# A change to a kernel

A Trainium2 kernel in raw Bass. Each change is traced through the code before it is run; then its result is given, and at the end why.

## The inputs

From the reference program:

~~~python
D_MODEL = 1024
BATCH = 1
SEQ = 256
DEPTH = 1
CONV_DIM = 512
CONV_WIDTH = 3
NSA_HEADS = 8
NSA_KV_GROUPS = 2
NSA_HPG = NSA_HEADS // NSA_KV_GROUPS
NSA_HEAD_DIM = 64
NSA_DIM = NSA_HEADS * NSA_HEAD_DIM
CMP_LEN = 32
CMP_STRIDE = 16
CMP_HIDDEN = 256
SLC_LEN = 64
SLC_TOPN = 8
SLC_FORCE_BONUS = 1e6
WINDOW = 512
NSA_QBLOCK = 64
GDN_HEADS = 4
GDN_HEAD_DIM = 128
GDN_DIM = GDN_HEADS * GDN_HEAD_DIM
GDN_CONV = 4
GDN_CHUNK = 64
N_BRANCH = 3
BRANCH_DIM = 512
IN_SPLITS = (3 * CONV_DIM, NSA_DIM, 6 * NSA_KV_GROUPS * NSA_HEAD_DIM, 3 * NSA_HEADS, 3 * GDN_DIM, GDN_DIM, GDN_HEADS, GDN_HEADS)
D_IN = 3 * CONV_DIM + NSA_DIM + 6 * NSA_KV_GROUPS * NSA_HEAD_DIM + 3 * NSA_HEADS + 4 * GDN_DIM + 2 * GDN_HEADS
MOE_GROUPS = 4
EXPERTS_PER_GROUP = 8
N_EXPERTS = MOE_GROUPS * EXPERTS_PER_GROUP
TOPK_IN_GROUP = 2
EXPERT_FF = 512
MOE_BLOCK = 256
RMS_EPS = 1e-6
NEG_INF = -1e30
DEPTH_2 = 2
CHUNK = 64
Q_BLOCK = 128
N_MIXERS = 2
EPS = 1e-6
MLA_HEADS = 16
MLA_NOPE = 64
def setup_inputs(seed=0):
    out = dict(first_inputs(seed))
    for name, value in second_inputs(seed + 1).items():
        if name != "x":
            out[name + "_2"] = value
    return out
def setup_inputs(seed=0):
    import zlib
    import numpy as np
    out = dict(_drawn_inputs(seed))
    spreads = {}
    factors = {'nsa_qk_gain': 6.034,
     'cmp_pe': 8.0,
     'gdn_out_gain': 4.513,
     'b_gate': 8.0,
     'b_router_group': 5.425,
     'b_router_expert': 4.423,
     'mla_q_norm_2': 8.0,
     'mla_kv_norm_2': 4.15,
     'ssm_conv_b_2': 15.08,
     'ssm_d_2': 10.47,
     'ssm_norm_2': 3.048}
    for name, (base, spread) in spreads.items():
        noise = np.random.default_rng([zlib.crc32(name.encode()), seed]).standard_normal(out[name].shape)
        drawn = base * np.exp(spread * noise) if base else spread * noise
        out[name] = __import__('jax').numpy.asarray(drawn.astype(out[name].dtype))
    for name, factor in factors.items():
        out[name] = (out[name] * factor).astype(out[name].dtype)
    return out
~~~

## The kernel

This version passes the check below. Parts that the changes do not touch are left out, as marked.

~~~python
import math
from contextlib import ExitStack, nullcontext
import concourse.bass as bass
import numpy as np
from concourse import mybir
F32 = mybir.dt.float32
F32R = mybir.dt.float32r
U32 = mybir.dt.uint32
I32 = mybir.dt.int32
ALU = mybir.AluOpType
MUL, ADD, SUB, MIN, MAX = ALU.mult, ALU.add, ALU.subtract, ALU.min, ALU.max
ACT = mybir.ActivationFunctionType
AX = mybir.AxisListType
P = 128
T = 256
NT = T // P
D = 1024
KD = D // P
UNIT = 4096
SLOTS = 4
PARTS, PART = 4, 1024
EPS = 1e-6
BIG = 1e30
class Signal:
    def __init__(self, sem):
        self.sem, self.n, self.now, self.table, self.total = sem, 0, {}, None, 1
# ... lines 27 to 31 left out
    def of(self, *name):
        return self.sem, 1 if self.table is None else self.table[name]
    def last(self):
        return self.sem, self.n
    def end(self):
        return self.sem, self.total
    def restart(self):
        self.table, self.total, self.now, self.n = self.now, self.n, {}, 0
# ... lines 40 to 44 left out
class Banks:
    def __init__(self, pairs):
        self.pairs, self.table, self.emptied = pairs, None, None
# ... lines 48 to 50 left out
        self.table, self.emptied = self.place, self.now
        self.place, self.now = {}, {}
        self.turn, self.holds, self.held = 0, [None] * 4, set()
    def take(self, p, *use):
# ... lines 55 to 58 left out
        if self.holds[b] is not None and self.table is not None:
# ... lines 60 to 67 left out
    def of(self, *use):
        return self.pairs[self.table[use] if self.table else 0]
    def empty(self, signal, *use):
        self.now.setdefault(use, []).append(signal.last())
class Ring:
    def __init__(self, tensor, semaphore, name):
        self.tensor = tensor
        self.slot_loaded = [semaphore(f"{name}_slot{n}_loaded") for n in range(SLOTS)]
        self.units, self.emptied, self.now, self.next = [], None, {}, 0
    def restart(self):
        self.emptied, self.now, self.next = self.now, {}, 0
    def add(self, src, columns):
        self.units.append((src, columns))
        return len(self.units) - 1
    def load(self, e, upto, expert=None):
        while self.next < upto:
            u = self.next
            src, columns = self.units[u][0](expert), self.units[u][1]
            if u >= SLOTS and self.emptied is not None:
# ... lines 87 to 98 left out
class Split:
    def __init__(self, ring, hi, lo, semaphore, name):
        self.ring, self.hi_t, self.lo_t = ring, hi, lo
        self.hi_made, self.lo_made, self.used = (Signal(semaphore(f"{name}_{s}")) for s in ("hi_made", "lo_made", "multiplied"))
        self.parts, self.first, self.count = [], {}, {}
# ... lines 104 to 108 left out
    def add(self, unit, views):
        self.first[unit], self.count[unit] = len(self.parts), len(views)
        for n, view in enumerate(views):
            self.parts.append((unit, view, n == 0, n == len(views) - 1))
    def end(self, unit):
        return self.first[unit] + self.count[unit]
    def buffers(self, n, shape):
        return [t[:, n % PARTS, 0:shape[1] * shape[2]].rearrange("p (k n) -> p k n", k=shape[1])
                for t in (self.hi_t, self.lo_t)]
    def make_hi(self, a, upto):
        while self.hi_n < upto:
            n = self.hi_n
            unit, view, first, _ = self.parts[n]
            src = view(self.ring.slot(unit))
            if first:
                a.wait_ge(*self.ring.loaded(unit))
            if n >= PARTS:
                a.wait_ge(self.used.sem, n - PARTS + 1)
            a.copy(self.buffers(n, src.shape)[0], src).then_inc(*self.hi_made.up())
            self.hi_n += 1
    def make_lo(self, v, upto):
        while self.lo_n < upto:
            n = self.lo_n
            unit, view, _, last = self.parts[n]
            src = view(self.ring.slot(unit))
            hi, lo = self.buffers(n, src.shape)
            v.wait_ge(self.hi_made.sem, n + 1)
            v.tensor_tensor(lo, src, hi.bitcast(F32), SUB).then_inc(*self.lo_made.up())
            if last:
                self.ring.empty(self.lo_made, unit)
            self.lo_n += 1
# ... lines 140 to 143 left out
    def multiplied(self, unit):
        return self.used.sem, self.end(unit)
# ... lines 146 to 160 left out
def finished(e, *stages):
    for st in stages:
        for s in st.signals:
            if s.total:
                e.wait_ge(*s.end())
def product(p, o, terms):
    for n, (l, r) in enumerate(terms):
        ins = p.matmul(o, l, r, start=n == 0, stop=n == len(terms) - 1)
    return ins
def split_product(p, o, l, r, start, stop):
    p.matmul(o, l[0], r[0], start=start, stop=False)
    p.matmul(o, l[1], r[0], start=False, stop=False)
    return p.matmul(o, l[0], r[1], start=False, stop=stop)
def rows(w, k0=0, k1=None):
    return w.rearrange("(k p) n -> p k n", p=P)[:, k0:k1, :]
# ... lines 176 to 178 left out
def tiles(pair, *index):
    return [t[(slice(None),) + index] for t in pair]
# ... lines 181 to 186 left out
def feature_parts(n_tiles=4):
    return [lambda slot, f=f: slot[:, 0:KD * n_tiles * P].rearrange("p (k n) -> p k n", k=KD)[:, :, f * P:(f + 1) * P]
            for f in range(n_tiles)]
def row_parts(n, kt=KD):
# ... lines 191 to 197 left out
class Moe:
    def __init__(self, name, n_exp, F, three):
        self.name, self.n_exp, self.F, self.three = name, n_exp, F, three
        self.chunks = [min(512, F - c0) for c0 in range(0, F, 512)]
        self.n_k = F // P
class Run:
    def __init__(self, moe, st, banks, ring, split, b):
        self.moe, self.st, self.banks, self.ring, self.split, self.b = moe, st, banks, ring, split, b
        self.units, self.three = {}, split is not None
    def multiplied(self, u):
        if self.three and u in self.split.first:
            return self.split.multiplied(u)
        return self.st.pe.of("unit", u)
def block(nc, A, out):
# ... lines 212 to 214 left out
    def sb(name, shape, dt=F32, where=None):
        return (where or ctx).enter_context(nc.sbuf_tensor(name, shape, dt))
    names = ("start", "mix", "gdn", "nsa", "merge", "proj", "moe1", "moe1_over", "mla", "ffn", "ssm", "ssm_out", "moe2",
             "moe2_over", "last")
    S = {name: Stage(name, semaphore) for name in names}
# ... lines 220 to 230 left out
    w_hi, w_lo = sb("w_hi", [P, PARTS, PART], F32R), sb("w_lo", [P, PARTS, PART], F32R)
    split = Split(ring, w_hi, w_lo, semaphore, "w")
# ... lines 233 to 237 left out
    hT = sb("hT", [P, KD, T])
    cols = sb("cols", [P, 4 * P])
    w_thin = sb("w_thin", [P, KD, 64])
    w_rout = sb("w_rout", [P, KD, 44])
    b_rout = sb("b_rout", [P, 36])
    cmp_w2 = sb("cmp_w2", [P, 2, 2, 64])
    gains = sb("gains", [P, 4, 64])
    gdn_ab = sb("gdn_ab", [P, 8])
# ... lines 246 to 251 stand in the diff
    staged_rows, where = [], {}
    for g, group in enumerate(((("norm_mix", 8), ("norm_ffn", 8), ("norm_g_2", 32), ("conv_a_w", 12), ("gdn_conv_w", 48),
# ... lines 254 to 270 left out
    h_mix = [sb(f"h_mix_{n}", [P, KD, T], F32R, where=mix) for n in ("hi", "lo")]
# ... lines 272 to 298 left out
    kb, Z = (hT[:, 4 * n:4 * n + 4, :].rearrange("p k t -> p (k t)").rearrange("p (n c) -> p n c", n=8) for n in range(2))
# ... lines 300 to 311 left out
    nqT = hT[0:64, :, :]
# ... lines 313 to 335 left out
    ys_ = [sb(f"ys_{n}", [P, 3, 4, T], F32R, where=mg) for n in ("hi", "lo")]
# ... lines 337 to 339 left out
    def moe_tensors(M, xn, where):
        t, n = M.name, M.n_exp
        M.xn = xn
        M.best, M.index = sb("best" + t, [P, NT, 8], where=where), sb("index" + t, [P, NT, 8], U32, where=where)
        M.idx, M.wts = sb("idx" + t, [P, NT, 8], where=where), sb("wts" + t, [P, NT, 4], where=where)
        M.gate, M.one = sb("gate" + t, [P, NT, n], where=where), sb("one" + t, [P, NT, n], where=where)
# ... lines 346 to 359 stand in the diff
    xn_ffn, ss_ffn = sb("xn_ffn", [P, NT, D], where=fe), sb("ss_ffn", [P, NT], where=fe)
    logits = sb("logits", [P, NT, 36], where=fe)
# ... lines 362 to 371 left out
    fgain = sb("fgain", [P, 2, KD])
# ... lines 373 to 376 left out
    oT = [sb(f"oT_{n}", [P, KD, T], F32R, where=mo) for n in ("hi", "lo")]
    ga_mla = sb("ga_mla", [P, NT, 512], where=mo)
    mo.close()
    pos_i = sb("pos_i", [NT, P], I32, where=ml)
# ... lines 381 to 390 left out
    h_mla = [sb(f"h_mla_{n}", [P, KD, T], F32R, where=mh) for n in ("hi", "lo")]
    xn_mla, ss_mla = sb("xn_mla", [P, NT, D], where=mh), sb("ss_mla", [P, NT], where=mh)
    spread0 = sb("spread0", [P, 2, 8, P], where=mh)
# ... lines 394 to 397 left out
    mqT = hT[0:96, :, :].rearrange("p (b h) t -> p b h t", b=2)
# ... lines 399 to 406 left out
    h_ff = [sb(f"h_f_{n}", [P, KD, T], F32R, where=ff) for n in ("hi", "lo")]
# ... lines 408 to 410 left out
    mid_ff = [sb(f"midf_{n}", [P, 22, T], F32R, where=ff) for n in ("hi", "lo")]
# ... lines 412 to 417 left out
    zTt = [sb(f"zT_{n}", [P, 16, T], F32R, where=so) for n in ("hi", "lo")]
# ... lines 419 to 432 left out
    h_ssm = [sb(f"h_ssm_{n}", [P, KD, T], F32R, where=si) for n in ("hi", "lo")]
# ... lines 434 to 440 left out
    Mt += [hT[:, k:k + 2, :].rearrange("p k t -> p (k t)")[:, 0:3 * P] for k in (4, 6)]
    y_ssm = hT[:, 0:4, :].rearrange("p k t -> p (k t)").rearrange("p (t n) -> p t n", t=NT)
# ... lines 443 to 476 left out
    def expert_units(run, i, gate, up, down):
        M = run.moe
# ... lines 479 to 491 stand in the diff
    for e in range(32):
        expert_units(run1, e, *(lambda _, w=w, e=e: A[w][0][e] for w in ("w_expert_gate", "w_expert_up", "w_expert_down")))
    units_moe1 = len(ring.units)
# ... lines 495 to 502 left out
    for c, nf in enumerate(ff_chunks):
        columns_unit(("ff", 0, c), A["ffn_w_gate_2"][0], 512 * c, nf * P, feature_parts(nf))
        columns_unit(("ff", 1, c), A["ffn_w_up_2"][0], 512 * c, nf * P, feature_parts(nf))
    for c, nf in enumerate(ff_chunks):
        columns_unit(("ff", 2, c), A["ffn_w_down_2"][0][512 * c:512 * c + nf * P, :], 0, D, row_parts(D, nf))
# ... lines 508 to 516 left out
    split_ends = (split.end(unit["out", 1]), split.end(unit["ssm_out", 3]), len(split.parts))
# ... lines 518 to 532 left out
    def norm_dve(v, st, xn, ss, gain, shift, h):
# ... lines 534 to 536 left out
        for k4 in (0, 4):
            v.wait_ge(*st.pe.of("hT", k4))
            ps = banks.of(st.name, "hT", k4)
            for k in range(4):
                src = ps[:, k * T:(k + 1) * T]
                if shift is None:
                    ins = v.tensor_scalar(hT[:, k4 + k, :], src, gain(k4 + k), None, MUL)
                else:
                    ins = v.tensor_scalar(hT[:, k4 + k, :], src, gain(k4 + k), shift(k4 + k), MUL, ADD)
                ins.then_inc(*st.dve.up("hT", k4))
            banks.empty(st.dve, st.name, "hT", k4)
            if h is not None:
                v.wait_ge(*st.act.of("h_hi", k4))
                v.tensor_tensor(h[1][:, k4:k4 + 4, :], hT[:, k4:k4 + 4, :], h[0][:, k4:k4 + 4, :].bitcast(F32),
                                SUB).then_inc(*st.dve.up("h", k4))
    def norm_pe(p, st, xn):
        p.wait_ge(*st.dve.of("xn"))
        for k4 in (0, 4):
            ps = banks.take(p, st.name, "hT", k4)
# ... lines 556 to 559 left out
            ins.then_inc(*st.pe.up("hT", k4))
    def norm_split_act(a, st, h):
        for k4 in (0, 4):
            a.wait_ge(*st.dve.of("hT", k4))
            a.copy(h[0][:, k4:k4 + 4, :], hT[:, k4:k4 + 4, :]).then_inc(*st.act.up("h_hi", k4))
    def by_feature_pe(p, u, h, n_tiles=4):
        ps = banks.take(p, "unit", u)
        for f in range(n_tiles):
            n = split.first[u] + f
            hi, lo = split.take(p, n)
            for k in range(KD):
                ins = split_product(p, ps[:, f * T:(f + 1) * T], (hi[:, k, :], lo[:, k, :]), tiles(h, k), k == 0, k == KD - 1)
            ins.then_inc(*split.used.up())
    def by_token_pe(p, u, h, outs, first=0, kt=KD, more=None):
        k0 = first
        for n in range(split.first[u], split.end(u)):
            hi, lo = split.take(p, n)
            kn = hi.shape[1]
            for half, out_ in enumerate(outs):
                for t in range(NT):
                    w = out_[t].shape[-1]
                    for k in range(kn):
                        last = k0 + k == kt - 1
                        ins = split_product(p, out_[t], tiles(h, k0 + k, slice(t * P, (t + 1) * P)),
                                            tuple(b[:, k, half * w:half * w + w] for b in (hi, lo)),
                                            k0 + k == 0, last and more is None)
                    if last and more is not None:
                        ins = more(out_[t])
            k0 += kn
# ... lines 589 to 620 left out
    def start_act(a):
# ... lines 622 to 643 left out
        a.wait_ge(*small.end())
# ... lines 645 to 655 left out
    def start_pe(p):
        st = S["start"]
        p.wait_ge(*consts.of("ident"))
        p.wait_ge(*small.end())
        ps = banks.take(p, "start", "cols")
# ... lines 661 to 663 left out
    def start_dve(v):
        st = S["start"]
        v.wait_ge(*small.end())
        v.wait_ge(*consts.of("ident"))
        v.wait_ge(*st.pe.of("cols"))
        ps = banks.of("start", "cols")
# ... lines 670 to 674 left out
        st = S["mix"]
# ... lines 676 to 683 left out
        st = S["mix"]
# ... lines 685 to 716 left out
        st = S["mix"]
# ... lines 718 to 728 left out
        ps = banks.of("unit", u).rearrange("p (f t) -> p f t", f=4)
# ... lines 730 to 746 left out
        st = S["mix"]
# ... lines 748 to 766 left out
        st = S["gdn"]
        e = st.pe
        finished(p, S["mix"])
        ps = banks.take(p, "thin")
# ... lines 771 to 781 left out
        ps = banks.take(p, "sums")
        product(p, ps[:, 0:8], [(upper[:, :], g8)])
        product(p, ps[:, 8:16], [(ones[:, :], g8)]).then_inc(*e.up("sums"))
        ps = banks.take(p, "rows")
# ... lines 786 to 789 left out
        ps = banks.take(p, "kk")
# ... lines 791 to 793 left out
        ps = banks.take(p, "kq")
# ... lines 795 to 798 left out
        ps = banks.take(p, "LT")
        transposes(p, ps, [L[:, n, :] for n in range(8)]).then_inc(*e.up("LT"))
        ps = banks.take(p, "k")
        transposes(p, ps, [kT(n % 4, n // 4) for n in range(8)]).then_inc(*e.up("k"))
        ps = banks.take(p, "v")
        transposes(p, ps, [qkvT[:, 8 + n % 4, (n // 4) * P:(n // 4 + 1) * P] for n in range(8)]).then_inc(*e.up("v"))
        p.wait_ge(*st.dve.of("XT", 0))
        ps = banks.take(p, "X")
# ... lines 807 to 827 left out
        ps = banks.take(p, "U")
# ... lines 829 to 831 left out
        ps = banks.take(p, "WT")
# ... lines 833 to 836 left out
        ps = banks.take(p, "ST")
# ... lines 838 to 841 left out
        ps = banks.take(p, "WS")
# ... lines 843 to 848 left out
        ps = banks.take(p, "AU")
# ... lines 850 to 853 left out
        ps = banks.take(p, "oT")
        transposes(p, ps, [X[:, n, :] for n in range(8)]).then_inc(*e.up("oT"))
    def gdn_act(a):
        st = S["gdn"]
# ... lines 858 to 899 left out
        st = S["gdn"]
# ... lines 901 to 933 left out
        ps = eight(banks.of("k"))
# ... lines 935 to 970 left out
        st = S["gdn"]
# ... lines 972 to 978 left out
    def attention_pe(p, st, s, pT, jobs, prepare=None):
# ... lines 980 to 1004 left out
    def attention_act(a, st, s, pT, mx, den, scale, jobs, prepare=None):
# ... lines 1006 to 1026 left out
    def attention_dve(v, st, s, mx, den, scale, jobs, score, finish, prepare=None):
# ... lines 1028 to 1078 left out
        st = S["nsa"]
# ... lines 1080 to 1088 left out
        ps = banks.take(p, "nkT")
# ... lines 1090 to 1092 left out
        ps = banks.take(p, "kcT")
# ... lines 1094 to 1104 left out
        ps = banks.take(p, "h1T")
        transposes(p, ps, [h1[:, j, P * c:P * c + P] for j in range(2) for c in range(2)]).then_inc(*e.up("h1T"))
        p.wait_ge(*st.act.of("h1T"))
        ps = banks.take(p, "kc")
# ... lines 1109 to 1111 left out
        ps = banks.take(p, "kcT2")
# ... lines 1113 to 1118 left out
        ps = banks.take(p, "ynT")
        transposes(p, ps, [yn[:, t, f * P:(f + 1) * P] for f in range(4) for t in range(NT)]).then_inc(*e.up("ynT"))
    def nsa_act(a):
        st = S["nsa"]
# ... lines 1123 to 1131 left out
        for k0, n in ((0, 8), (8, 2), (10, 2)):
            a.wait_ge(*st.dve.of("squares", k0))
# ... lines 1134 to 1161 left out
        ps = banks.of("kcT2")
# ... lines 1163 to 1170 left out
    def nsa_norm_dve(v, buf, c0, n, gain, scale, k0):
        st = S["nsa"]
# ... lines 1173 to 1179 left out
        v.wait_ge(*st.act.of("rn", k0))
# ... lines 1181 to 1203 left out
    def nsa_dve(v):
        st = S["nsa"]
        d = st.dve
        cap = split_ends[0]
        for n in range(3):
            split.make_lo(v, min(split.end(unit["nsa", n]) + PARTS, cap))
# ... lines 1210 to 1237 left out
    def merge_pe(p):
        st = S["merge"]
        for r in range(3):
            p.wait_ge(*st.dve.of("ys", r))
            pairs = [banks.take(p, "branch", r, half) for half in range(2)]
            by_token_pe(p, unit["branch", r], tiles(ys_, r),
# ... lines 1244 to 1249 left out
    def merge_act(a):
        st = S["merge"]
        cap = split_ends[0]
# ... lines 1253 to 1255 left out
        for r in range(3):
            for half in range(2):
                u = unit["gate", r, half]
                split.make_hi(a, min(split.end(u) + PARTS, cap))
# ... lines 1260 to 1264 left out
    def merge_dve(v):
        st = S["merge"]
        d = st.dve
        cap = split_ends[0]
# ... lines 1269 to 1271 left out
        for r in range(3):
            for half in range(2):
                u = unit["gate", r, half]
                split.make_lo(v, min(split.end(u) + PARTS, cap))
# ... lines 1276 to 1296 left out
    def turned_dve(v, st, dst, n_f):
        for f0 in range(0, n_f, 4):
            hi, lo = (t[:, f0:f0 + 4, :].rearrange("p f t -> p (f t)") for t in dst)
            v.wait_ge(*st.act.of("turned", f0))
            v.tensor_tensor(lo, banks.of(st.name, "turned", f0), hi.bitcast(F32), SUB).then_inc(*st.dve.up("turned"))
            banks.empty(st.dve, st.name, "turned", f0)
    def proj_pe(p):
        st = S["proj"]
        finished(p, S["merge"])
        turned_pe(p, st, merged, KD)
# ... lines 1307 to 1311 left out
    def proj_act(a):
        st = S["proj"]
        finished(a, S["merge"])
        turned_act(a, st, mT, KD)
        split.make_hi(a, split_ends[0])
    def proj_dve(v):
        st = S["proj"]
        turned_dve(v, st, mT, KD)
        for half in range(2):
            u = unit["out", half]
            split.make_lo(v, split_ends[0])
# ... lines 1323 to 1354 left out
        ps = banks.take(p, st.name, "places")
# ... lines 1356 to 1358 left out
    def places_dve(v, st, M):
# ... lines 1360 to 1363 left out
        ps = banks.of(st.name, "places")
# ... lines 1365 to 1369 left out
        v.tensor_copy(M.tf[:, 0:1], M.rank[:, n - 1:n]).then_inc(*d.up())
        settle(v, v.tensor_tensor(M.over[:, :], M.over[:, :], M.slots[0:1, 0, 0:n], MUL), d)
        for k in range(MOST_OVER):
            settle(v, v.tensor_scalar(M.num[:, :], M.rank[:, :], float(k + 1), None, ALU.is_equal), d)
            settle(v, v.tensor_tensor(M.num[:, :], M.num[:, :], M.over[:, :], MUL), d)
            settle(v, v.tensor_reduce(M.tf[:, k + 1:k + 2], M.num[:, :], AX.X, MAX), d)
        settle(v, v.tensor_copy(M.tab[:, :], M.tf[:, :]), d, "table")
    def before(run, i, ch):
        n = len(run.moe.chunks)
# ... lines 1379 to 1382 left out
        return None
    def last_up(run, i):
# ... lines 1385 to 1396 stand in the diff
        ps = run.banks.take(p, st.name, "xg", i)
        for k in range(KD):
            ins = product(p, ps[:, k * P:(k + 1) * P], [(M.xn[:, t, k * P:(k + 1) * P], M.sel[:, t, :]) for t in range(NT)])
        ins.then_inc(*st.pe.up("gathered", i))
    def scatter_pe(p, run, i):
        M, st = run.moe, run.st
        p.wait_ge(*st.act.of("y", i))
        for t in range(NT):
            ps = run.banks.take(p, st.name, "scatter", i, t)
            for half in range(2):
                ins = product(p, ps[:, half * 512:(half + 1) * 512],
                              [(M.selgT[:, t * P:(t + 1) * P], M.ysb[:, half * 512:(half + 1) * 512])])
            ins.then_inc(*st.pe.up("scattered", i, t))
    def mid_pe(p, run, i, ch):
        M, st = run.moe, run.st
        p.wait_ge(*st.dve.of("mid", i, ch))
        ps = run.banks.take(p, st.name, "mid", i, ch)
        for f in range(M.chunks[ch] // P):
            ins = p.transpose(ps[:, f * P:(f + 1) * P], M.mid[:, ch % 2, f * P:(f + 1) * P], ident[:, :])
        ins.then_inc(*st.pe.up("mid", i, ch))
    def expert_pe(p, run, i, after_gate, after_up, before_down):
        M, st = run.moe, run.st
        for ch, n in enumerate(M.chunks):
            ps = run.banks.take(p, st.name, "gu", i, ch)
            for g in range(2):
                u, o = run.units[i, g, ch], ps[:, g * 512:g * 512 + n]
                if run.three and u in run.split.first:
                    p.wait_ge(*st.dve.of("xg_split", i))
                    for part in range(4):
                        w = run.split.take(p, run.split.first[u] + part)
                        for k in range(2):
                            ins = split_product(p, o, tiles(M.xg_split, 2 * part + k), tiles(w, k),
                                                part + k == 0, part == 3 and k == 1)
                        ins.then_inc(*run.split.used.up())
                else:
                    p.wait_ge(*st.dve.of("xg", i))
                    p.wait_ge(*run.ring.loaded(u))
                    w = run.ring.slot(u)[:, 0:KD * n].rearrange("p (k n) -> p k n", k=KD)
                    product(p, o, [(M.xg[:, k, :], w[:, k, :]) for k in range(KD)]).then_inc(*st.pe.up("unit", u))
# ... lines 1436 to 1442 left out
        mid_pe(p, run, i, len(M.chunks) - 1)
        before_down()
        p.wait_ge(*st.dve.of("selg", i))
        ps = run.banks.take(p, st.name, "selgT", i)
# ... lines 1447 to 1454 stand in the diff
            kn = min(4, M.n_k - k0)
            if run.three and u in run.split.first:
                for k in range(kn):
# ... lines 1458 to 1465 stand in the diff
                w = run.ring.slot(u)[:, 0:kn * D].rearrange("p (k n) -> p k n", k=kn)
                for k in range(kn):
                    for half in range(2):
                        cut = slice(half * 512, (half + 1) * 512)
# ... lines 1470 to 1483 stand in the diff
            a.wait_ge(*st.dve.of("xg", i))
            a.copy(M.xg_split[0][:, :, :], M.xg[:, :, :]).then_inc(*st.act.up("xg_hi", i))
    def mid_act(a, run, i, ch):
        M, st = run.moe, run.st
        nf = M.chunks[ch] // P
        ps = run.banks.of(st.name, "mid", i, ch)[:, 0:nf * P]
# ... lines 1490 to 1497 stand in the diff
            run.banks.empty(st.act, st.name, "mid", i, ch)
# ... lines 1499 to 1512 stand in the diff
        if i:
            a.wait_ge(*st.pe.of("scattered", i - 1, 1))
# ... lines 1515 to 1521 stand in the diff
    def select_dve(v, run, i, e):
        M, st = run.moe, run.st
# ... lines 1524 to 1527 left out
    def gather_dve(v, run, i):
        M, st = run.moe, run.st
# ... lines 1530 to 1533 left out
        v.tensor_tensor(M.xg[:, :, :], eight(run.banks.of(st.name, "xg", i)), M.gain8.unsqueeze(2).to_broadcast([P, KD, P]),
                        MUL).then_inc(*d.up("xg", i))
        run.banks.empty(d, st.name, "xg", i)
        if M.shift8 is not None:
            v.wait_ge(*d.last())
            v.tensor_tensor(M.xg[:, :, :], M.xg[:, :, :], M.shift8.unsqueeze(2).to_broadcast([P, KD, P]), ADD).then_inc(*d.up("xg", i))
        if run.three:
            v.wait_ge(*st.act.of("xg_hi", i))
            v.tensor_tensor(M.xg_split[1][:, :, :], M.xg[:, :, :], M.xg_split[0][:, :, :].bitcast(F32), SUB).then_inc(*d.up("xg_split", i))
    def scatter_dve(v, run, i):
        M, st = run.moe, run.st
        for t in range(NT):
            v.wait_ge(*st.pe.of("scattered", i, t))
            if i:
                v.wait_ge(*st.dve.of("acc", i - 1, t))
            v.tensor_tensor(M.acc[:, t, :], M.acc[:, t, :], run.banks.of(st.name, "scatter", i, t), ADD).then_inc(*st.dve.up("acc", i, t))
# ... lines 1550 to 1559 stand in the diff
    def expert_dve(v, run, i, e, after_gate, after_up, before_down):
        M, st = run.moe, run.st
        d = st.dve
        if i:
            v.wait_ge(*st.pe.of("selgT", i - 1))
        for t in range(NT):
# ... lines 1566 to 1577 stand in the diff
                v.wait_ge(*st.pe.of("mid", *before(run, i, ch)))
            v.tensor_tensor(M.mid[:, ch % 2, 0:n], M.sil[:, ch % 2, 0:n], run.banks.of(st.name, "gu", i, ch)[:, 512:512 + n],
                            MUL).then_inc(*d.up("mid", i, ch))
            run.banks.empty(d, st.name, "gu", i, ch)
        after_up()
# ... lines 1583 to 1589 stand in the diff
        n = run.moe.n_exp
        gather_pe(p, run, 0)
# ... lines 1592 to 1607 left out
    def experts_dve(v, run, over, aside=(nothing, nothing)):
# ... lines 1609 to 1625 left out
    def over_cases(e, run, over):
        e.wait_ge(*run.st.dve.of("table"))
        table = run.moe.tab
        count = e.value_load(table[0:1, 0:1], min_val=0, max_val=MOST_OVER)
        for k in range(MOST_OVER):
            expert = e.value_load(table[0:1, k + 1:k + 2], min_val=0, max_val=run.moe.n_exp - 1)
# ... lines 1632 to 1645 left out
    def ada_sum_dve(v, j):
        st = S["moe1"]
# ... lines 1648 to 1653 left out
        for k in range(1, KD):
# ... lines 1655 to 1658 left out
        st = S["moe1"]
        p.wait_ge(*st.dve.of("ada", j))
        ps = banks.take(p, "ada", j)
# ... lines 1662 to 1665 left out
        st = S["moe1"]
# ... lines 1667 to 1674 left out
    def moe1_pe(p):
        st = S["moe1"]
        norm_pe(p, st, xn_ffn)
        p.wait_ge(*st.dve.of("hT", 4))
        ps = banks.take(p, "moe1", "logits")
        for t in range(NT):
            ins = product(p, ps[:, t * 512:t * 512 + 36], [(hT[:, k, t * P:(t + 1) * P], w_rout[:, k, 0:36]) for k in range(KD)])
# ... lines 1682 to 1685 left out
        st = S["moe1"]
# ... lines 1687 to 1695 left out
        st = S["moe1"]
# ... lines 1697 to 1769 left out
        st = S["mla"]
# ... lines 1771 to 1780 left out
        ps = banks.take(p, "pos")
# ... lines 1782 to 1816 left out
        st = S["mla"]
# ... lines 1818 to 1822 left out
        ps = banks.take(p, "mqT", g4)
        transposes(p, ps, [mq[:, t, 96 * (h4 + j):96 * (h4 + j) + 96] for j in range(4) for t in range(NT)]).then_inc(*st.pe.up("mqT", g4))
        ps = banks.take(p, "mkT", g4)
# ... lines 1826 to 1828 left out
        st = S["mla"]
# ... lines 1830 to 1840 left out
        st = S["mla"]
# ... lines 1842 to 1863 left out
        st = S["mla"]
# ... lines 1865 to 1898 left out
    def rope_dve(v, heads, t, n):
# ... lines 1900 to 1903 left out
        for k, (half, table) in enumerate(((a, cos), (b, sin), (a, sin), (b, cos))):
            v.tensor_tensor(r[k], half, table, MUL).then_inc(*d.up())
# ... lines 1906 to 1908 left out
    def angles_dve(v):
        st = S["mla"]
        d = st.dve
        v.wait_ge(*positions.end())
# ... lines 1913 to 1935 left out
        st = S["mla"]
# ... lines 1937 to 1969 left out
        st = S["ffn"]
# ... lines 1971 to 1973 left out
        for c, nf in enumerate(ff_chunks):
# ... lines 1975 to 1981 left out
    def ffn_act(a):
        st = S["ffn"]
# ... lines 1984 to 1987 left out
        for c, nf in enumerate(ff_chunks):
# ... lines 1989 to 1993 left out
            a.activation(sil_ff[:, c % 2, 0:nf * T], banks.of("unit", u)[:, 0:nf * T], ACT.Silu).then_inc(*st.act.up("sil", c))
# ... lines 1995 to 1997 left out
            a.copy(mid_ff[0][:, 4 * c:4 * c + nf, :].rearrange("p f t -> p (f t)"), gated_ff[:, 0:nf * T]).then_inc(*st.act.up("mid", c))
        for c in range(len(ff_chunks)):
            split.make_hi(a, min(split.end(unit["ff", 2, c]) + PARTS, cap))
    def ffn_dve(v):
        st = S["ffn"]
# ... lines 2003 to 2005 left out
        for c, nf in enumerate(ff_chunks):
# ... lines 2007 to 2012 left out
            v.tensor_tensor(gated_ff[:, 0:nf * T], sil_ff[:, c % 2, 0:nf * T], banks.of("unit", u)[:, 0:nf * T], MUL).then_inc(*d.up("gated", c))
            banks.empty(d, "unit", u)
            hi, lo = (t[:, 4 * c:4 * c + nf, :].rearrange("p f t -> p (f t)") for t in mid_ff)
            v.wait_ge(*st.act.of("mid", c))
            v.tensor_tensor(lo, gated_ff[:, 0:nf * T], hi.bitcast(F32), SUB).then_inc(*d.up("mid", c))
# ... lines 2018 to 2025 left out
    def ssm_pe(p):
        st = S["ssm"]
# ... lines 2028 to 2038 left out
        ps = banks.take(p, "dt")
        for t in range(NT):
            ins = product(p, ps[:, t * 512:t * 512 + 32], [(hT[:, k, t * P:(t + 1) * P], w_thin[:, k, 32:64]) for k in range(KD)])
        ins.then_inc(*e.up("dt"))
        p.wait_ge(*st.dve.of("da"))
        ps = banks.take(p, "daT")
        transposes(p, ps, [da[:, t, :] for t in range(NT)]).then_inc(*e.up("daT"))
        p.wait_ge(*st.dve.of("csT"))
        ps = banks.take(p, "cs")
# ... lines 2048 to 2079 left out
        ps = banks.take(p, "decay", h)
        product(p, ps[:, 0:T], [(ident[0:32, h:h + 1].to_broadcast([32, P]), csT[:, :])]).then_inc(*S["ssm"].pe.up("decay", h))
    def ssm_act(a):
        st = S["ssm"]
        e = st.act
        cap = split_ends[1]
# ... lines 2086 to 2089 left out
        for c in range(4):
            u = unit["ssm", c]
            split.make_hi(a, split.end(u) + PARTS)
# ... lines 2093 to 2096 left out
        for n in range(6):
            u = unit["ssm", 4 + n]
            split.make_hi(a, min(split.end(u) + PARTS, cap))
# ... lines 2100 to 2128 left out
    def decays_dve(v, h):
        st = S["ssm"]
        M, _ = dec_parts(h)
# ... lines 2132 to 2134 left out
        ps = banks.of("decay", h)
# ... lines 2136 to 2139 left out
        st = S["ssm"]
        M, c = dec_parts(h)
        v.wait_ge(*st.act.of("decay", h))
        v.scalar_tensor_tensor(M[:, 0:T], M[:, 0:T], dt[:, 0, h:h + 1], c[:, 0:T], MUL, MUL).then_inc(*st.dve.up())
        v.scalar_tensor_tensor(M[:, T:T + P], M[:, T:T + P], dt[:, 1, h:h + 1], c[:, T:T + P], MUL, MUL).then_inc(*st.dve.up("M", h))
    def ssm_dve(v):
        st = S["ssm"]
        d = st.dve
        cap = split_ends[1]
# ... lines 2149 to 2151 left out
        for c in range(4):
            split.make_lo(v, split.end(unit["ssm", c]) + PARTS)
        v.memset(upad2[:, :, :, 0:3], 0.0).then_inc(*d.up("pad"))
        for n in range(6):
            split.make_lo(v, min(split.end(unit["ssm", 4 + n]) + PARTS, cap))
# ... lines 2157 to 2184 left out
        for g in range(4):
# ... lines 2186 to 2193 left out
            cut = slice(512 * g, 512 * g + 512)
            v.wait_ge(*st.act.of("xs"))
            settle(v, v.tensor_tensor(tmpy[:, :, :].rearrange("p t (h d) -> p t h d", d=64),
                                      xs[:, :, cut].rearrange("p t (h d) -> p t h d", d=64),
# ... lines 2198 to 2201 left out
            settle(v, v.tensor_tensor(z[:, :, cut], z[:, :, cut], tmpy[:, :, :], MUL), d, "z", g)
# ... lines 2203 to 2206 left out
    def ssm_out_pe(p):
        st = S["ssm_out"]
# ... lines 2209 to 2212 left out
        for n in range(4):
            p.wait_ge(*st.dve.of("zT", n))
            by_token_pe(p, unit["ssm_out", n], zTt, outs, first=4 * n, kt=16)
    def ssm_out_act(a):
        st = S["ssm_out"]
        finished(a, S["ssm"])
# ... lines 2219 to 2225 stand in the diff
        finished(v, S["ssm"])
        for n in range(4):
# ... lines 2228 to 2232 left out
                v.tensor_scalar(zs[:, n % 2, f, :], banks.of("ssm_out", "turned", f0)[:, f * T:(f + 1) * T],
                                col("ssm_norm_2", f0 + f), None, MUL).then_inc(*d.up("zs", n))
# ... lines 2235 to 2241 stand in the diff
            banks.empty(d, "ssm_out", half)
    def moe2_pool(g):
        finished(g, S["ssm_out"])
        gates_pool(g, moe2)
    def moe2_pe(p):
        st = S["moe2"]
        norm_pe(p, st, xn_moe)
        p.wait_ge(*st.dve.of("hT", 4))
        ps = banks.take(p, "moe2", "logits")
        for t in range(NT):
            ins = product(p, ps[:, t * 512:t * 512 + 8], [(hT[:, k, t * P:(t + 1) * P], w_rout[:, k, 36:44]) for k in range(KD)])
# ... lines 2253 to 2256 left out
        st = S["moe2"]
# ... lines 2258 to 2266 left out
        st = S["moe2"]
# ... lines 2268 to 2273 left out
    def last_dve(v):
        st = S["last"]
# ... lines 2276 to 2279 left out
        v.wait_ge(*final_gain.end())
# ... lines 2281 to 2284 left out
        st = S["last"]
        a.wait_ge(*st.dve.of("x"))
        norm_act(a, st, total, fs)
    def sync(s):
        ring.load(s, run1.units[0, 2, 0] + 1)
        finished(s, S["proj"])
        for j in range(32):
            ring.load(s, run1.units[j, 2, 0] + 1)
            ada_load(s, j)
        for k, e in over_cases(s, run1, over1):
            over1.ring.load(s, over1.units[k, 2, 0] + 1, e)
        ring.load(s, len(ring.units))
        for k, e in over_cases(s, run2, over2):
            over2.ring.load(s, over2.units[k, 2, 20] + 1, e)
# ... lines 2299 to 2372 left out
~~~

## The check

Each version is built for the chip and then run in the instruction-level simulator with its race detector on. The run must end, and the outputs must be finite and agree with the reference within bounds. A version can fail by a data race, a semaphore race, a deadlock, NaN or inf, wrong values, a read of memory that it has not written, or a refusal by the build. The simulator fills memory that was never written with NaN and refuses most reads of bytes that still belong to an earlier tile.

## Change 1, to the kernel above

~~~diff
--- before.py
+++ after.py
@@ -246,6 +246,7 @@
     ssm_v = sb("ssm_v", [P, 3, 32])
     cond = sb("cond", [P, 8])
     mod_all = sb("mod_all", [P, 96])
+    tables = {t: sb("table" + t, [1, 4], I32) for t in "12"}
     start = ExitStack()
     staged = sb("staged", [P, 4, P], where=start)
     start.close()
@@ -346,14 +347,15 @@
         M.iota, M.slots = sb("iota" + t, [P, n], where=where), sb("slots" + t, [P, 2, P], where=where)
         M.pos, M.some = sb("pos" + t, [P, NT, n], where=where), sb("some" + t, [P, NT, n], where=where)
         M.sel, M.selg = sb("sel" + t, [P, NT, P], where=where), sb("selg" + t, [P, NT, P], where=where)
-        M.selgT, M.xg = sb("selgT" + t, [P, NT * P], where=where), sb("xg" + t, [P, KD, P], where=where)
+        M.selgT = sb("selgT" + t, [P, NT * P], where=where)
+        M.xg = hT[:, 0:4, :].rearrange("p k t -> p (k t)").rearrange("p (k c) -> p k c", k=KD)
         if M.three:
             M.xg_split = [sb(f"xg_{s}" + t, [P, KD, P], F32R, where=where) for s in ("hi", "lo")]
-            M.midT_split = [sb(f"midT_{s}" + t, [P, 12, P], F32R, where=where) for s in ("hi", "lo")]
+            M.midT_split = [sb(f"midT_{s}" + t, [P, M.n_k, P], F32R, where=where) for s in ("hi", "lo")]
         M.sil, M.mid = sb("sil" + t, [P, 2, 512], where=where), sb("mid" + t, [P, 2, 512], where=where)
         M.midT, M.ysb = sb("midT" + t, [P, M.n_k, P], where=where), sb("ysb" + t, [P, D], where=where)
         M.over, M.rank, M.num = (sb(s + t, [1, n], where=where) for s in ("over", "rank", "num"))
-        M.tf, M.tab = sb("tf" + t, [1, 4], where=where), sb("tab" + t, [1, 4], I32, where=where)
+        M.tf, M.tab = sb("tf" + t, [1, 4], where=where), tables[t]
     fe = ExitStack()
     ada_buf = sb("ada_buf", [P, 2, KD, ADA], where=fe)
     ada_sum = sb("ada_sum", [P, 2, ADA], where=fe)
@@ -479,13 +481,13 @@
         for ch, n in enumerate(M.chunks):
             for g, w in enumerate((gate, up)):
                 u = run.units[i, g, ch] = run.ring.add(lambda e, w=w, ch=ch, n=n: rows(w(e)[:, 512 * ch:512 * ch + n]), KD * n)
-                if run.split and (ch, g) != (0, 0):
+                if run.split:
                     run.split.add(u, [lambda slot, k=2 * s, n=n: slot[:, 0:KD * n].rearrange("p (k n) -> p k n", k=KD)[:, k:k + 2, :]
                                       for s in range(4)])
         for k0 in range(0, M.n_k, 4):
             kn = min(4, M.n_k - k0)
             u = run.units[i, 2, k0] = run.ring.add(lambda e, k0=k0, kn=kn: rows(down(e)[128 * k0:128 * (k0 + kn), :]), kn * D)
-            if run.split and k0 % 8 == 4:
+            if run.split:
                 run.split.add(u, [lambda slot, k=k, kn=kn: slot[:, 0:kn * D].rearrange("p (k n) -> p k n", k=kn)[:, k:k + 1, :]
                                   for k in range(kn)])
     run1 = Run(moe1, S["moe1"], banks, ring, None, 0)
@@ -1385,12 +1387,6 @@
         return run.units[i, 1, len(run.moe.chunks) - 1]
     def last_down(run, i):
         return run.units[i, 2, (run.moe.n_k - 1) // 4 * 4]
-    def next_split(run, i, g, ch):
-        if g == 2:
-            u = run.units.get((i, 2, ch + 4))
-        else:
-            u = run.units[i, 1, ch] if g == 0 else run.units.get((i, 0, ch + 1))
-        return u if u is not None and run.three and u in run.split.first else None
     def gather_pe(p, run, i):
         M, st = run.moe, run.st
         p.wait_ge(*st.dve.of("sel", i))
@@ -1447,8 +1443,7 @@
         for t in range(NT):
             ins = p.transpose(ps[:, t * P:(t + 1) * P], M.selg[:, t, :], ident[:, :])
         ins.then_inc(*st.pe.up("selgT", i))
-        for ch in range(len(M.chunks))[-2:]:
-            p.wait_ge(*(st.dve if M.three and run.three and ch % 2 else st.act).of("midT", i, ch))
+        p.wait_ge(*(st.dve if run.three else st.act).of("midT", i, len(M.chunks) - 1))
         ps = run.banks.take(p, st.name, "down", i)
         for k0 in range(0, M.n_k, 4):
             u = run.units[i, 2, k0]
@@ -1458,8 +1453,8 @@
                     w = run.split.take(p, run.split.first[u] + k)
                     for half in range(2):
                         cut = slice(half * 512, (half + 1) * 512)
-                        ins = split_product(p, ps[:, cut], tiles(M.midT_split, (k0 - 4) // 2 + k), tiles(w, 0, cut),
-                                            False, k0 + k == M.n_k - 1)
+                        ins = split_product(p, ps[:, cut], tiles(M.midT_split, k0 + k), tiles(w, 0, cut),
+                                            k0 + k == 0, k0 + k == M.n_k - 1)
                     ins.then_inc(*run.split.used.up())
             else:
                 p.wait_ge(*run.ring.loaded(u))
@@ -1470,14 +1465,12 @@
                         ins = p.matmul(ps[:, cut], M.midT[:, k0 + k, :], w[:, k, cut], start=k0 + k == 0, stop=k0 + k == M.n_k - 1)
                 ins.then_inc(*st.pe.up("unit", u))
                 run.ring.empty(st.pe, u)
-    def hi_of_next(a, run, i, g, ch):
-        u = next_split(run, i, g, ch)
-        if u is not None:
-            run.split.make_hi(a, run.split.end(u))
-    def lo_of_next(v, run, i, g, ch):
-        u = next_split(run, i, g, ch)
-        if u is not None:
-            run.split.make_lo(v, run.split.end(u))
+    def hi_after(a, run, u):
+        if run.three:
+            run.split.make_hi(a, min(run.split.end(u) + PARTS, split_ends[2]))
+    def lo_after(v, run, u):
+        if run.three:
+            run.split.make_lo(v, min(run.split.end(u) + PARTS, split_ends[2]))
     def gather_act(a, run, i):
         M, st = run.moe, run.st
         if run.three:
@@ -1490,8 +1483,8 @@
         a.wait_ge(*st.pe.of("mid", i, ch))
         if i:
             a.wait_ge(*run.multiplied(last_down(run, i - 1)))
-        if run.three and ch % 2:
-            a.copy(M.midT_split[0][:, 2 * (ch - 1):2 * (ch - 1) + nf, :].rearrange("p f c -> p (f c)"),
+        if run.three:
+            a.copy(M.midT_split[0][:, 4 * ch:4 * ch + nf, :].rearrange("p f c -> p (f c)"),
                    ps).then_inc(*st.act.up("midT_hi", i, ch))
         else:
             a.copy(M.midT[:, 4 * ch:4 * ch + nf, :].rearrange("p f c -> p (f c)"), ps).then_inc(*st.act.up("midT", i, ch))
@@ -1499,14 +1492,14 @@
     def expert_act(a, run, i, after_up):
         M, st = run.moe, run.st
         for ch, n in enumerate(M.chunks):
-            hi_of_next(a, run, i, 0, ch)
+            hi_after(a, run, run.units[i, 0, ch])
             a.wait_ge(*run.multiplied(run.units[i, 0, ch]))
             if before(run, i, ch):
                 a.wait_ge(*st.dve.of("mid", *before(run, i, ch)))
             a.activation(M.sil[:, ch % 2, 0:n], run.banks.of(st.name, "gu", i, ch)[:, 0:n], ACT.Silu).then_inc(*st.act.up("sil", i, ch))
             if ch:
                 mid_act(a, run, i, ch - 1)
-            hi_of_next(a, run, i, 1, ch)
+            hi_after(a, run, run.units[i, 1, ch])
         after_up()
         mid_act(a, run, i, len(M.chunks) - 1)
         a.wait_ge(*st.pe.of("selgT", i))
@@ -1515,7 +1508,7 @@
         a.copy(M.selgT[:, :], run.banks.of(st.name, "selgT", i)[:, 0:NT * P]).then_inc(*st.act.up("selgT", i))
         run.banks.empty(st.act, st.name, "selgT", i)
         for k0 in range(0, M.n_k, 4):
-            hi_of_next(a, run, i, 2, k0)
+            hi_after(a, run, run.units[i, 2, k0])
         a.wait_ge(*run.multiplied(last_down(run, i)))
         a.copy(M.ysb[:, :], run.banks.of(st.name, "down", i)).then_inc(*st.act.up("y", i))
         run.banks.empty(st.act, st.name, "down", i)
@@ -1550,10 +1543,10 @@
             run.banks.empty(st.dve, st.name, "scatter", i, t)
     def mid_dve(v, run, i, ch):
         M, st = run.moe, run.st
-        if not (run.three and ch % 2):
+        if not run.three:
             return
         nf = M.chunks[ch] // P
-        hi, lo = (t[:, 2 * (ch - 1):2 * (ch - 1) + nf, :].rearrange("p f c -> p (f c)") for t in M.midT_split)
+        hi, lo = (t[:, 4 * ch:4 * ch + nf, :].rearrange("p f c -> p (f c)") for t in M.midT_split)
         v.wait_ge(*st.act.of("midT_hi", i, ch))
         v.tensor_tensor(lo, run.banks.of(st.name, "mid", i, ch)[:, 0:nf * P], hi.bitcast(F32), SUB).then_inc(*st.dve.up("midT", i, ch))
         run.banks.empty(st.dve, st.name, "mid", i, ch)
@@ -1566,12 +1559,12 @@
             v.tensor_scalar(M.selg[:, t, :], M.slots[:, run.b, :], M.pos[:, t, bass.ds(e, 1)], M.gate[:, t, bass.ds(e, 1)],
                             ALU.is_equal, MUL).then_inc(*d.up("selg", i))
         for ch, n in enumerate(M.chunks):
-            lo_of_next(v, run, i, 0, ch)
+            lo_after(v, run, run.units[i, 0, ch])
             if ch:
                 mid_dve(v, run, i, ch - 1)
             else:
                 after_gate()
-            lo_of_next(v, run, i, 1, ch)
+            lo_after(v, run, run.units[i, 1, ch])
             v.wait_ge(*st.act.of("sil", i, ch))
             v.wait_ge(*run.multiplied(run.units[i, 1, ch]))
             if before(run, i, ch):
@@ -1583,7 +1576,7 @@
         mid_dve(v, run, i, len(M.chunks) - 1)
         before_down()
         for k0 in range(0, M.n_k, 4):
-            lo_of_next(v, run, i, 2, k0)
+            lo_after(v, run, run.units[i, 2, k0])
     def nothing(*_):
         pass
     def experts_pe(p, run, over, aside=nothing):
@@ -2219,7 +2212,7 @@
         for n in range(4):
             a.wait_ge(*st.dve.of("zs", n))
             a.copy(zTt[0][:, 4 * n:4 * n + 4, :], zs[:, n % 2, :, :]).then_inc(*st.act.up("zT", n))
-        split.make_hi(a, split_ends[1])
+        split.make_hi(a, split_ends[1] + PARTS)
     def ssm_out_dve(v):
         st = S["ssm_out"]
         d = st.dve
@@ -2235,7 +2228,7 @@
             banks.empty(d, "ssm_out", "turned", f0)
             v.wait_ge(*st.act.of("zT", n))
             v.tensor_tensor(zTt[1][:, f0:f0 + 4, :], zs[:, n % 2, :, :], zTt[0][:, f0:f0 + 4, :].bitcast(F32), SUB).then_inc(*d.up("zT", n))
-        split.make_lo(v, split_ends[1])
+        split.make_lo(v, split_ends[1] + PARTS)
         v.wait_ge(*split.multiplied(unit["ssm_out", 3]))
         for half in range(2):
             gated_add(v, st, half, 0, halves_of(banks.of("ssm_out", half)), ga_ssm[:, :, :]).then_inc(*d.up("x"))
~~~

### Trace

1. Hunks in order.
 - New persistent `tables` holds two [1,4] I32 tensors, keyed "1" and "2".
 - `M.xg` becomes a view of `hT[:, 0:4, :]`, `M.midT_split` grows from 12 to `M.n_k` tiles, and `M.tab` becomes `tables[t]`.
 - `expert_units` puts every unit of a split run into `split`.
 - `next_split` goes. `hi_of_next`/`lo_of_next` become `hi_after`/`lo_after`, which target `end(u) + PARTS` capped at `split_ends[2]`.
 - The down product waits only for the last chunk's `midT`. Its split index becomes `k0 + k`, and its start flag `k0 + k == 0`.
 - `mid_act`/`mid_dve` split every chunk.
 - `ssm_out` makes `PARTS` parts past `split_ends[1]` on ACT and DVE.

2. `tables`. `sb` with `where` absent enters `ctx`, so the tensors outlive every stage. `places_dve` writes `M.tab` under signal `"table"`. `over_cases` begins with `e.wait_ge(*run.st.dve.of("table"))`, so the first `value_load` follows the write. The key must equal `M.name`, and the line that makes the `Moe` objects is left out.

3. Shape of the new `xg`. `hT` is [128, 8, 256], so four rows give 1024 floats, viewed as [128, 8, 128]. The gather writes all of it from `eight(...)` of PSUM, 1024 columns. It is SBUF fp32, legal for the DVE write, the ACT copy and the PE operand, and dim 0 is still the partition.

4. Does the first gather overwrite `hT` while the logits product reads it? `moe1_pe` multiplies `hT[:, k, ...]` for all k, and later `gather_pe(p, run, 0)` ends in `st.pe.up("gathered", i)`. `gather_dve` consumes that bank; its wait lies in lines 1530-1533, left out. Independently, `gather_pe` waits for `sel`, which is computed from the routing that comes from the logits. The Trainium skill's TensorE page says matmuls start and complete in program order, so the gathered increment implies that the logits reads are over. The DVE's own `hT` writes were waited for by PE (`dve.of("hT", 4)`) before those reads, so write after write is chained too.

5. Does a later stage touch `hT` while `xg` is live? `norm_dve` of the next stage first does `v.wait_ge(*st.pe.of("hT", k4))`, and those transposes follow all expert products on PE. The ACT read in `gather_act` is followed by the DVE wait `st.act.of("xg_hi", i)`. Other aliases (`kb`, `Z`, `nqT`, `mqT`, `Mt`, `y_ssm`) belong to attention, gdn and ssm stages. `y_ssm` is done before moe2, whose norm itself rewrites all of `hT`. The aside work printed for moe1 uses `ada_sum` and `ada_buf`.

6. Reuse of `xg` between experts had to be ordered when it was its own tensor; the new alias changes none of its readers except the gate unit of chunk 0 in the split run, which now reads `xg_split`. That unit waits for `dve.of("xg_split", i)`, written after `xg_hi`, so both halves exist. The later overwrite must wait for the last up product, and `multiplied(last_up)` counts a unit that was split in both versions. The exact wait in `gather_dve` is left out.

7. Part counts. A gate or up unit gives four parts of [2, n], at most 1024 columns, fitting `PART`. A down unit gives kn parts of [1, 1024]. `units[k, 2, 20]` in `sync` shows that the last down block starts at 20, so `n_k` is 21 to 24 and there are six chunks. Take 22: blocks 0 to 16 have four parts, block 20 has two.

8. First trip. `ssm_out_act` makes parts to `split_ends[1] + 4`. Part n waits for `used >= n - 3`, at the last `used >= split_ends[1]`, the finished `ssm_out` product. PE needs nothing more from ACT or DVE for that product: its zT and parts were made earlier in both queues. The target is the first gate of expert 0 if its units follow next, as the cap structure suggests. Its `ring.loaded` comes from `ring.load(s, len(ring.units))`, which does not wait for moe2.

9. Expert 0, chunk 0. PE multiplies the gate. ACT `hi_after(gate)` waits for those four uses and makes the up parts; DVE `lo_after(gate)` follows. DVE reaches `after_gate` with the up parts made. ACT then does Silu on `multiplied(gate)`, now the split count, and `hi_after(up)` waits for the up product. DVE waits there for gate 1, whose hi parts ACT makes after the up product; that Silu needs no DVE result of this chunk. No cycle.

10. Middle chunk 3. ACT: up parts, Silu, `mid_act(2)`, gate 4 parts. DVE: up lo, `mid_dve(2)` waiting `midT_hi`, gate 4 lo, then `mid`. `mid_pe(2)` needs `dve.of("mid", i, 2)`, produced in the previous trip. Whether PE places it before or after the up product (lines 1436-1442 left out), up's parts precede `mid_act(2)` on ACT. It holds.

11. Chunk 5 is new: `hi_after(up 5)` prepares down block 0. It asks for the up product's completion and the load into the slot of gate 4, whose `lo_made` released it. DVE's `lo_after(up 5)` stands before `mid(5)`, but ACT reaches that make after Silu(5) and `mid_act(4)`, neither needing `mid(5)`. No cycle there.

12. Down blocks. `hi_after(down 16)` reaches two parts of block 20 and two of the next expert's gate. That gate's slot was block 8's, released by lo parts already made. `hi_after(down 20)` adds the other two gate parts and needs all down uses, which ACT then awaits anyway for `ysb`. For expert 7 the cap stops at `len(split.parts)`.

13. Does one wait cover all `midT_split` tiles? DVE increments `midT` for chunks 0 to 5 in order, each through a wait on `midT_hi`. The count for chunk 5 implies both halves of every chunk. In unsplit runs all chunks come from ACT, and run1 has only chunk 0. Index check: `4*ch + nf` reaches `n_k`, and PE reads `k0 + k`, the same order. `start` is true at block 0, part 0 on both 512-column halves, each its own bank, so the first-matmul clearing described on the skill's PSUM page harms no other half.

14. Overwrite for the next expert: `mid_act` waits `multiplied(last_down(run, i - 1))` before writing hi, and lo follows `midT_hi`. The `mid` bank is released by DVE in the split run and by ACT only inside `else`. The two engines read it one after the other, so no bank collision arises.

15. Space. Each `xg` frees 4096 bytes. `midT_split` grows by 2·(n_k−12)·512, that is 10240 at 22 tiles. Net growth is about 6 to 8 KiB, in the moe2 group only. The total cannot be formed from the printed lines.

16. Weighing: no printed line gives an unordered access or a cycle. The riskiest access is `xg` over `hT`; the data chain logits, `sel`, `gathered` and PE program order close it. Left open are, among others, the space total, the key `M.name` and any left-out line that names the chunk 0 gate's old `"unit"` signal. The forecast is a pass.

Verdict before the run: it passes the check (chance of passing: 81 in 100).

### Result

The version passed the check. It also gave the right result on a Trainium2 chip.

## Why change 1 passed

A near version failed with a data race:

~~~text
RaceCondition: Single-core race (core 0)
WRITE(spread0) without proper synchronization with prior op READ(tab1) which is PE_sequencer instruction #3984, but this WRITE is only synchronized with PE_sequencer instructions through #3983.
Prior Instruction I-14456 :  PE TensorLoad wait:S[moe1_dve_done]>=58 out=[R[PE_tmp_load_tab1_14455]] in=[dt.int32@tab1_set:[[4, 1], [1, 1]]] 
Current Instruction I-6964 : DVE TensorTensor out=[dt.float32@spread0_set+1024:[[2048, 128], [1, 1024]]] in=[dt.float32@ident_set:[[128, 128], [0, 8], [1, 128]], dt.float32@mod_set+40:[[48, 128], [1, 8], [0, 128]]] op=AluOpType.mult  update:S[mla_dve_done]++1
~~~

From that version to this one:

~~~diff
--- before.py
+++ after.py
@@ -247,4 +247,5 @@
     cond = sb("cond", [P, 8])
     mod_all = sb("mod_all", [P, 96])
+    tables = {t: sb("table" + t, [1, 4], I32) for t in "12"}
     start = ExitStack()
     staged = sb("staged", [P, 4, P], where=start)
@@ -355,5 +356,5 @@
         M.midT, M.ysb = sb("midT" + t, [P, M.n_k, P], where=where), sb("ysb" + t, [P, D], where=where)
         M.over, M.rank, M.num = (sb(s + t, [1, n], where=where) for s in ("over", "rank", "num"))
-        M.tf, M.tab = sb("tf" + t, [1, 4], where=where), sb("tab" + t, [1, 4], I32, where=where)
+        M.tf, M.tab = sb("tf" + t, [1, 4], where=where), tables[t]
     fe = ExitStack()
     ada_buf = sb("ada_buf", [P, 2, KD, ADA], where=fe)
~~~

The weak point is the life of the table bytes. In `over_cases` an engine waits for `"table"` and then reads `table[0:1, 0:1]` with `e.value_load`. That orders the read after the write in `places_dve`. In the lines printed, the load itself carries no increment, so a later stage cannot wait on the load directly.

In the near version `M.tab` was made with `where=where`, inside a stage's stack, whose bytes are reused. The message shows the consequence: `PE TensorLoad` of `tab1_set` at element 0, which is the count load, waits for `S[moe1_dve_done]>=58` as PE_sequencer instruction #3984. The DVE multiply writing `spread0` is ordered with PE_sequencer only through #3983. `spread0` is allocated with `where=mh`; its write fell on the old table's bytes.

`tables = {t: sb("table" + t, [1, 4], I32) for t in "12"}` has no `where`, so `sb` enters `ctx`, and `M.tab` becomes `tables[t]`. No stage's tensor can then take those bytes, and the unsignalled read needs no order with later writers. The deciding rule comes from the message: a write over reused bytes must be ordered after the earlier sequencer read. Whether the near version goes wrong on a chip was not run.

The trace in hindsight. The forecast was right. Step 2 holds the deciding fact, "the tensors outlive every stage", but uses it only for write before read; reuse after the load is never asked, and step 16 ranks `xg` over `hT` as riskiest instead. One figure is false: step 15's "about 6 to 8 KiB" for the 21 to 24 tiles of step 7; 21 tiles give 9216 − 4096 = 5120 bytes, so 5 to 8 KiB. Steps 4, 6 and 10 rest partly on left-out lines, and step 8 on a guess about unit order. The pass settles the open doubts on space, the key `M.name` and chunk 0's old `"unit"` signal.

To carry over. When a tensor read by register loads lies in memory that later stages reuse, check that something those stages wait for covers the last load, not only that the load follows the write.
